# A change to a kernel

A Trainium2 kernel in raw Bass. Each change is traced through the code before it is run; then its result is given, and at the end why.

## The inputs

From the reference program:

~~~python
D_MODEL = 1024
BATCH = 1
SEQ = 512
DEPTH = 1
CHUNK = 64
EPS = 1e-6
D_RNN = 1024
RNN_BLOCKS = 8
RNN_BW = D_RNN // RNN_BLOCKS
CONV_W = 4
RG_C = 8.0
GLA_HEADS = 4
GLA_DK = 128
GLA_DV = 256
GLA_RANK = 16
GLA_TAU = 16.0
N_EXPERTS = 128
TOP_K = 8
D_EXPERT = 256
D_SHARED = 256
ROUTED_SCALE = 2.5
MOE_BLOCK = 64
IN_SPLITS = (D_RNN, D_RNN, GLA_HEADS * GLA_DK, GLA_HEADS * GLA_DK, GLA_HEADS * GLA_DV, GLA_HEADS * GLA_DV, GLA_RANK, D_MODEL, D_MODEL)
N_IN = 2 * D_RNN + 2 * GLA_HEADS * GLA_DK + 2 * GLA_HEADS * GLA_DV + GLA_RANK + 2 * D_MODEL
kernel_name = 'hybrid_rglru_gla_moe_adaln_encoder'
_drawn_inputs = setup_inputs
def setup_inputs(seed: int = 0) -> dict:
    key = jax.random.key(seed)
    ks = jax.random.split(key, 32)
    L, D = DEPTH, D_MODEL
    def nrm(k, shape, scale):
        return jax.random.normal(k, shape, jnp.float32) * scale
    def gain(k, shape):
        return 1.0 + 0.02 * jax.random.normal(k, shape, jnp.float32)
    a_pow = jax.random.uniform(ks[12], (L, D_RNN), jnp.float32, minval=0.9, maxval=0.999)
    a0 = a_pow ** (1.0 / RG_C)
    rg_lambda = jnp.log(a0) - jnp.log1p(-a0)
    return {
        'x': nrm(ks[0], (BATCH, SEQ, D), 1.0),
        'c': nrm(ks[1], (BATCH, D), 1.0),
        'ada_w': nrm(ks[2], (L, D, 6 * D), 0.5 * D ** -0.5),
        'ada_b': nrm(ks[3], (L, 6 * D), 0.02),
        'norm1_g': gain(ks[4], (L, D)),
        'w_in': nrm(ks[5], (L, D, N_IN), D ** -0.5),
        'conv_w': nrm(ks[6], (L, CONV_W, D_RNN), CONV_W ** -0.5),
        'conv_b': nrm(ks[7], (L, D_RNN), 0.02),
        'rg_wa': nrm(ks[8], (L, RNN_BLOCKS, RNN_BW, RNN_BW), RNN_BW ** -0.5),
        'rg_ba': nrm(ks[9], (L, D_RNN), 0.02),
        'rg_wx': nrm(ks[10], (L, RNN_BLOCKS, RNN_BW, RNN_BW), RNN_BW ** -0.5),
        'rg_bx': nrm(ks[11], (L, D_RNN), 0.02),
        'rg_lambda': rg_lambda,
        'gla_w_up': nrm(ks[13], (L, GLA_RANK, GLA_HEADS * GLA_DK), GLA_RANK ** -0.5),
        'gla_b_up': nrm(ks[14], (L, GLA_HEADS * GLA_DK), 0.02),
        'gla_norm_g': gain(ks[15], (L, GLA_HEADS, GLA_DV)),
        'w_branch_a': nrm(ks[16], (L, D_RNN, D), D_RNN ** -0.5),
        'w_branch_b': nrm(ks[17], (L, GLA_HEADS * GLA_DV, D), (GLA_HEADS * GLA_DV) ** -0.5),
        'w_out': nrm(ks[18], (L, D, D), D ** -0.5),
        'norm2_g': gain(ks[19], (L, D)),
        'router_w': nrm(ks[20], (L, D, N_EXPERTS), D ** -0.5),
        'router_b': nrm(ks[21], (L, N_EXPERTS), 0.01),
        'exp_w_gu': nrm(ks[22], (L, N_EXPERTS, D, 2 * D_EXPERT), D ** -0.5),
        'exp_w_down': nrm(ks[23], (L, N_EXPERTS, D_EXPERT, D), D_EXPERT ** -0.5),
        'shared_w_gu': nrm(ks[24], (L, D, 2 * D_SHARED), D ** -0.5),
        'shared_w_down': nrm(ks[25], (L, D_SHARED, D), D_SHARED ** -0.5),
        'final_g': gain(ks[26], (D,)),
    }
def setup_inputs(seed=0):
    import zlib
    import numpy as np
    out = dict(_drawn_inputs(seed))
    spreads = {}
    factors = {'norm1_g': 3.348,
     'rg_ba': 49.061,
     'rg_bx': 37.958,
     'gla_b_up': 7.915,
     'gla_norm_g': 22.325,
     'final_g': 7.63,
     'conv_b': 4.903,
     'norm2_g': 6.638,
     'router_b': 4.176}
    for name, (base, spread) in spreads.items():
        noise = np.random.default_rng([zlib.crc32(name.encode()), seed]).standard_normal(out[name].shape)
        drawn = base * np.exp(spread * noise) if base else spread * noise
        out[name] = __import__('jax').numpy.asarray(drawn.astype(out[name].dtype))
    for name, factor in factors.items():
        out[name] = (out[name] * factor).astype(out[name].dtype)
    return out
~~~

## The kernel

This version passes the check below. Parts that the changes do not touch are left out, as marked.

~~~python
from contextlib import ExitStack
import concourse.bass as bass
from concourse import mybir
ALU = mybir.AluOpType
ACT = mybir.ActivationFunctionType
F32 = mybir.dt.float32
F32R = mybir.dt.float32r
BF16 = mybir.dt.bfloat16
U32 = mybir.dt.uint32
AX_X = mybir.AxisListType.X
P = 128
T = 512
TT = T // P
D = 1024
KT = D // P
NC = 512
CHUNK = 64
NCHUNK = T // CHUNK
HEADS = 4
DK = 128
DV = 256
RANK = 16
RNN_BLOCKS = 8
CONV_W = 4
RG_C = 8.0
EPS = 1e-6
E = 128
TOP_K = 8
DE = 256
MOE_BLOCKS = (T * TOP_K - E) // P + E
UNROLL, SPAN = 3, 6
SPANS = -(-MOE_BLOCKS // (UNROLL * SPAN))
TABLE = SPANS * SPAN * UNROLL + UNROLL
ROUTED_SCALE = 2.5
BANKS = 8
CW, CB, BA, BX, LAM, GN, SH1, SC1, N1 = 0, 32, 40, 48, 56, 64, 72, 80, 88
VECS = 96
W_RX, W_RG, W_Q, W_K, W_V, W_OG, W_LR, W_GA, W_GB = 0, 1024, 2048, 2560, 3072, 4096, 5120, 5136, 6160
ADA_AFTER = {("ya", 0): (4, 5), ("ga", 1): (6, 7), ("ya", 1): (8, 9), ("out", 0): (10, 11)}
PIECES = 4
PK = KT // PIECES
SPLITS = 5
def plan():
    jobs = [("vectors", "dve")]
    jobs += [(("uT", k), "act") for k in range(6)]
    jobs += [("first_mods", "dve")]
    jobs += [(("uT", k), "act") for k in range(6, KT)]
    jobs += [("lr", "act")]
    jobs += [(("gate", t), "dve") for t in range(TT)]
    jobs += [(("v", n, t), "act") for n in range(2) for t in range(TT)]
    jobs += [(("rem", t), "act") for t in range(TT)]
# ... lines 52 to 66 left out
    for gate, y in (("gb", "yb"), ("ga", "ya")):
# ... lines 68 to 82 left out
def layer_program(nc, x, c, ada_w, ada_b, norm1_g, w_in, conv_w, conv_b, rg_wa, rg_ba, rg_wx, rg_bx,
# ... lines 84 to 86 left out
    J = {name: n for n, (name, _) in enumerate(jobs)}
    emptied_by = [engine for _, engine in jobs]
    emptied_n = [emptied_by[:n + 1].count(emptied_by[n]) for n in range(len(jobs))]
    with ExitStack() as ctx:
        def sb(name, shape, dt=F32, where=ctx):
            return where.enter_context(nc.sbuf_tensor(name, shape, dt))
        def sem(name):
            return ctx.enter_context(nc.semaphore(name))
        psum = ctx.enter_context(nc.psum_tensor("psum", [P, BANKS, NC], F32))
        u2_dram = nc.dram_tensor("u2_rows", (T, D), F32, kind="Internal").ap()
        sum_dram = nc.dram_tensor("expert_sum", (T + P, D), F32, kind="Internal").ap()
        x_tok = sb("x_tok", [P, TT, D])
# ... lines 99 to 109 left out
        mods = sb("mods", [P, 8, NC])
# ... lines 111 to 129 left out
        x_first = mods[:, :, :].rearrange("p (t a) n -> p t (a n)", a=2)
# ... lines 131 to 137 left out
        la = sb("la", [P, TT, NC], F32, mix)
# ... lines 139 to 200 left out
        sum_tok = u2T[:, :, :].rearrange("p (t a) n -> p t (a n)", a=2)
        moe.close()
        job_done = sem("job_done")
        act_emptied = sem("act_emptied")
        dve_emptied = sem("dve_emptied")
        act_own = sem("act_own")
        dve_own = sem("dve_own")
        pool_own = sem("pool_own")
        consts_ready = sem("consts_ready")
        x_in = sem("x_in")
        c_in = sem("c_in")
        small_in = sem("small_in")
        rows_in = sem("rows_in")
        piece_in = [sem(f"piece_in{p}") for p in range(PIECES)]
        pieces_done = sem("pieces_done")
        hi_ready = sem("hi_ready")
        split_used = sem("split_used")
        shared_in = [sem(f"shared_in{s}") for s in range(2)]
        gates_in = sem("gates_in")
# ... lines 220 to 229 left out
        mods_in = sem("mods_in")
# ... lines 231 to 287 left out
        def bank(name):
            return psum[:, J[name] % BANKS, :]
        def wait_job(eng, name):
            eng.wait_ge(job_done, J[name] + 1)
        def wait_emptied(eng, name):
            n = J[name]
            eng.wait_ge(act_emptied if emptied_by[n] == "act" else dve_emptied, emptied_n[n])
        class Own:
            def __init__(self, eng, s):
                self.eng, self.s, self.n = eng, s, 0
            def __call__(self, ins):
                self.n += 1
                ins.then_inc(self.s, 1)
            def settle(self):
                self.eng.wait_ge(self.s, self.n)
        wl = w_in[0]
        k_major = lambda w: w.rearrange("(k p) n -> p k n", p=P)
        ada = lambda i: (("ada", i), k_major(ada_w[0])[:, :, i * NC:(i + 1) * NC])
        of_w_in = lambda name, col, n: ((name, n), k_major(wl)[:, :, col + n * NC:col + (n + 1) * NC])
        chunks = [ada(i) for i in range(4)]
        chunks += [of_w_in(name, col, n) for name, col, parts in (("v", W_V, 2), ("k", W_K, 1), ("q", W_Q, 1), ("rx", W_RX, 2), ("rg", W_RG, 2), ("og", W_OG, 2))
                   for n in range(parts)]
        for gate, y, col, w in (("gb", "yb", W_GB, w_branch_b), ("ga", "ya", W_GA, w_branch_a)):
            for n in range(2):
                chunks += [of_w_in(gate, col, n)] + [ada(i) for i in ADA_AFTER.get((gate, n), ())]
                chunks += [((y, n), k_major(w[0])[:, :, n * NC:(n + 1) * NC])] + [ada(i) for i in ADA_AFTER.get((y, n), ())]
        for n in range(2):
            chunks += [(("out", n), k_major(w_out[0])[:, :, n * NC:(n + 1) * NC])] + [ada(i) for i in ADA_AFTER.get(("out", n), ())]
        C = {name: n for n, (name, _) in enumerate(chunks)}
        split_names = [name for name, _ in chunks if name[0] != "ada"]
        S = {name: n for n, name in enumerate(split_names)}
        def last_job(name):
            kind, n = name
            return (kind, n, TT - 1) if kind in ("v", "out") else (kind, 4 * n + 3)
        def raw(p):
            return ring[:, 0, PK * p:PK * p + PK]
        def place_of(name, p):
            return (PIECES * S[name] + p) % SPLITS
        def split_hi(act, name):
            for p in range(PIECES):
                act.wait_ge(piece_in[p], 16 * (C[name] + 1))
                before = PIECES * S[name] + p - SPLITS
                if before >= 0:
                    m, q = divmod(before, PIECES)
                    if q < PIECES - 1:
                        act.wait_ge(split_used, (PIECES - 1) * m + q + 1)
                    else:
                        wait_job(act, last_job(split_names[m]))
                act.activation(w_hi[:, place_of(name, p)], raw(p), ACT.Copy).then_inc(hi_ready, 1)
        def split_lo(dve, name):
            for p in range(PIECES):
                at = place_of(name, p)
                dve.wait_ge(hi_ready, PIECES * S[name] + p + 1)
                dve.tensor_tensor(w_lo[:, at], raw(p), w_hi[:, at].bitcast(F32), ALU.subtract).then_inc(pieces_done, 1)
# ... lines 342 to 347 left out
        x_rows = x[0].rearrange("(t p) d -> p t d", p=P)
        SMALL = 3
# ... lines 350 to 368 left out
        def _(sp):
            for n, (name, src) in enumerate(chunks):
                for p in range(PIECES):
                    if n:
                        sp.wait_ge(pieces_done, PIECES * (n - 1) + p + 1)
                    sp.dma_start(raw(p), src[:, PK * p:PK * p + PK]).then_inc(piece_in[p], 16)
            sp.wait_ge(pieces_done, PIECES * len(chunks))
            sp.dma_start(sgu_w, k_major(shared_w_gu[0])).then_inc(shared_in[0], 16)
            sp.wait_ge(m_split, KT)
            sp.dma_start(sdown_w, shared_w_down[0].rearrange("(j p) n -> p j n", p=P)).then_inc(shared_in[1], 16)
            wait_job(sp, ("out", 1, TT - 1))
            wait_emptied(sp, ("out", 1, TT - 1))
            sp.wait_ge(tables_ready, 1)
            def load_down(b, s, done=None):
                live = sp.value_load(live_of[0:1, bass.ds(b, 1)], min_val=0, max_val=1)
                with sp.If(live > 0):
                    e = sp.value_load(expert_of[0:1, bass.ds(b, 1)], min_val=0, max_val=E - 1)
                    fresh = sp.value_load(fresh_of[0:1, bass.ds(b, 1)], min_val=0, max_val=1)
                    order = sp.value_load(order_of[0:1, bass.ds(b, 1)], min_val=0, max_val=E)
                    place = order % UNROLL
                    if done is not None:
                        sp.wait_ge(y_psum, done)
                    sp.dma_start(w_dn[:, bass.ds(place, 1)].rearrange("p o j n -> p (o j) n"), expert_dn[bass.ds(e, 1)].rearrange("o p j n -> p (o j) n"),
                                 cond=fresh > 0, bounds_check="skip_entire_dma").then_inc(w_loaded[s], 16)
            def load_gu(b, first=False):
                fresh = sp.value_load(fresh_of[0:1, bass.ds(b, 1)], min_val=0, max_val=1)
                with sp.If(fresh > 0):
                    e = sp.value_load(expert_of[0:1, bass.ds(b, 1)], min_val=0, max_val=E - 1)
                    order = sp.value_load(order_of[0:1, bass.ds(b, 1)], min_val=0, max_val=E)
                    for p in range(PIECES):
                        if not first:
                            sp.wait_ge(gu_split, order * PIECES + p + 1)
                        sp.dma_start(gu_raw[:, PK * p:PK * p + PK], expert_gu[bass.ds(e, 1), :, PK * p:PK * p + PK].rearrange("o p k f -> p (o k) f")).then_inc(gu_in[p], 16)
            load_gu(0, first=True)
            load_down(0, 0)
            load_gu(1)
            load_down(1, 1)
            load_gu(2)
            load_down(2, 2)
            for i, s, b in live_blocks(sp, ask=False):
                load_gu(b + UNROLL)
                load_down(b + UNROLL, s, 2 * b + 4)
            sp.wait_ge(experts_done, 1)
            sp.dma_start(sum_tok, sum_dram[0:T].rearrange("(t p) d -> p t d", p=P)).then_inc(sum_in, 16)
            for t in range(TT):
                sp.wait_ge(out_ready, t + 1)
                sp.dma_start(out[0].rearrange("(t p) d -> p t d", p=P)[:, t], x_tok[:, t]).then_inc(stored, 16)
            sp.wait_ge(stored, 16 * TT)
        @block.gpsimd
        def _(pool):
            count = Own(pool, pool_own)
            def own(ins):
                count(ins)
                count.settle()
            own(pool.memset(ident[:], 0.0))
            own(pool.memset(ones[:], 1.0))
            own(pool.memset(ones_b[:], 1.0))
            own(pool.memset(later[:], 1.0))
            own(pool.memset(tri[:], 1.0))
            own(pool.memset(in_chunk[:], 0.0))
            own(pool.memset(eps[:], EPS))
            own(pool.memset(lrT, 1.0))
            own(pool.affine_select(ident[:], ident[:], [[-1, P]], ALU.not_equal, 1.0, base=0, channel_multiplier=1))
            own(pool.affine_select(later[:], later[:], [[-1, P]], ALU.is_gt, 0.0, base=0, channel_multiplier=1))
            own(pool.affine_select(tri[:], tri[:], [[1, P]], ALU.is_gt, 0.0, base=0, channel_multiplier=-1))
            own(pool.memset(in_chunk[0:CHUNK, 0:1], 1.0))
            own(pool.memset(in_chunk[CHUNK:P, 1:2], 1.0))
            own(pool.iota(iota_row[:], [[1, P]], base=0, channel_multiplier=0, allow_small_or_imprecise_dtypes=True))
            own(pool.iota(block_start[:], [[P, TABLE]], base=0, channel_multiplier=0, allow_small_or_imprecise_dtypes=True))
            own(pool.iota(dummy_row[:], [[0, 1]], base=T + 1, channel_multiplier=1, allow_small_or_imprecise_dtypes=True))
            own(pool.memset(later[CHUNK:P, 0:CHUNK], 0.0))
            pool.nop().then_inc(consts_ready, 1)
            wait_job(pool, ("out", 1, TT - 1))
            pool.memset(xg[:], 0.0).then_inc(xg_zero, 1)
            own(pool.iota(tok_cols[:, :, 0:1], [[0, TT], [0, 1]], base=1, channel_multiplier=1, allow_small_or_imprecise_dtypes=True))
            own(pool.iota(tok_cols[:, :, 1:2], [[P, TT], [0, 1]], base=0, channel_multiplier=0, allow_small_or_imprecise_dtypes=True))
            pool.nop().then_inc(xg_zero, 1)
            for t in range(2):
                pool.wait_ge(u2_out[t % 2], 32)
            pool.wait_ge(sum_started, 16)
            pool.wait_ge(xg_zero, 1)
            pool.dma_start(sum_dram[T:T + P], xg[:, 0]).then_inc(scattered, 16)
            pool.wait_ge(scattered, 16)
            pool.wait_ge(tables_ready, 1)
            def step(n):
                if not isinstance(n, int) or n > 0:
                    pool.wait_ge(step_done, n)
                pool.tensor_tensor(step_word[:], ones[0:1, 0:1], ones[0:1, 0:1], ALU.mult).then_inc(step_done, 1)
            def gather(b, s, n):
                pool.wait_ge(idx_ready, b + 1)
                step(n)
                pool.indirect_dma_start(xg[:, s], None, u2_dram, bass.IndirectOffsetOnAxis(row_idx[:, s], 0),
                                        bounds_check=T - 1, oob_is_err=False).then_inc(gathered[s], 16)
            gather(0, 0, 0)
            gather(1, 1, 1)
            for i, s, b in live_blocks(pool):
                pool.wait_ge(xT_psum, 2 * b + 2)
                gather(b + 2, (s + 2) % UNROLL, 2 * b + 2)
                pool.wait_ge(scattered, 16 * b + 16)
                pool.wait_ge(y_ready, 2 * b + 4)
                pool.wait_ge(add_ready, b + 1)
                step(2 * b + 3)
                pool.indirect_dma_start(sum_dram, bass.IndirectOffsetOnAxis(add_idx[:, s], 0), y_rows[:], None,
                                        compute_op=ALU.add, bounds_check=T + P - 1, oob_is_err=True).then_inc(scattered, 16)
            live_n = pool.value_load(live_count[0:1, 0:1], min_val=1, max_val=MOE_BLOCKS)
            pool.wait_ge(scattered, 16 * live_n + 16)
            pool.wait_ge(step_done, 2 * live_n + 2)
            pool.tensor_tensor(step_word[:], ones[0:1, 0:1], ones[0:1, 0:1], ALU.mult).then_inc(experts_done, 1)
        @block.scalar
        def _(act):
            own = Own(act, act_own)
            act.dma_start(c_col[:], c.rearrange("o (k p) -> p (o k)", p=P), allow_slow_non_contiguous=True).then_inc(c_in, 16)
            act.dma_start(x_first, x_rows).then_inc(x_in, 16)
            act.wait_ge(c_in, 16)
            act.activation(c_col[:], c_col[:], ACT.Silu).then_inc(c_ready, 1)
            act.dma_start(vec_rows[CW:CW + 32, :], conv_w[0].rearrange("j (k p) -> (j k) p", p=P)).then_inc(rows_in, 16)
            for at, v in ((CB, conv_b), (BA, rg_ba), (BX, rg_bx), (LAM, rg_lambda)):
                act.dma_start(vec_rows[at:at + 8, :], v.rearrange("o (k p) -> (o k) p", p=P)).then_inc(rows_in, 16)
            act.dma_start(vec_rows[GN:GN + 8, :], gla_norm_g[0].rearrange("h (k p) -> (h k) p", p=P)).then_inc(rows_in, 16)
            act.dma_start(vec_rows[SH1:SH1 + 16, :], ada_b[:, 0:2 * D].rearrange("o (k p) -> (o k) p", p=P)).then_inc(rows_in, 16)
            act.dma_start(vec_rows[N1:N1 + 8, :], norm1_g.rearrange("o (k p) -> (o k) p", p=P)).then_inc(rows_in, 16)
            act.dma_start(wlr[:], k_major(wl)[:, :, W_LR:W_LR + RANK]).then_inc(small_in, 16)
            act.dma_start(wup[0:RANK, :], gla_w_up[0]).then_inc(small_in, 16)
            act.dma_start(wup[RANK:RANK + 1, :], gla_b_up).then_inc(small_in, 16)
            act.wait_ge(x_in, 16)
            for t in range(TT):
                if t:
                    act.wait_ge(sums1, t)
                act.activation(tmp_tok[:, 0], x_first[:, t], ACT.Square, accum_out=stat[:, t:t + 1]).then_inc(sums1, 1)
            act.wait_ge(sums1, TT)
            act.wait_ge(consts_ready, 1)
            act.activation(rstd[:, 0:TT], stat[:, 0:TT], ACT.Sqrt, bias=eps[:], scale=1.0 / D).then_inc(roots1, 1)
            act.wait_ge(rstd_ready, 1)
            for t in range(TT):
                act.activation(x_first[:, t], x_first[:, t], ACT.Copy, scale=rstd[:, t:t + 1]).then_inc(xn_ready, 1)
            act.wait_ge(small_in, 16 * SMALL)
            act.activation(wlr_hi[:], wlr[:], ACT.Copy).then_inc(lr_split, 1)
# ... lines 506 to 519 left out
            for t in range(TT):
                wait_emptied(act, ("gate", t))
                own(act.activation(er[:, t], la[:, t], ACT.Abs))
                own.settle()
# ... lines 524 to 532 left out
            for n in range(2):
                for t in range(TT):
                    if t == TT - 1:
                        split_hi(act, (("v", 1), ("k", 0))[n])
                    wait_job(act, ("v", n, t))
                    act.activation(v_tok[:, t, n * NC:(n + 1) * NC], bank(("v", n, t)), ACT.Copy).then_inc(act_emptied, 1)
            for t in range(TT):
                act.wait_ge(la_ready, t + 1)
# ... lines 541 to 558 left out
            for h in range(HEADS):
                wait_job(act, ("ss", h))
                act.activation(la[:, h], bank(("ss", h)), ACT.Sqrt, bias=eps[:], scale=1.0 / DV).then_inc(act_emptied, 1)
            for n in range(2):
                split_hi(act, (("rx", 1), ("rg", 0))[n])
# ... lines 564 to 585 left out
            for j in range(KT):
                if j % 4 == 3:
                    split_hi(act, (("rg", 1), ("og", 0))[j // 4])
                wait_job(act, ("rg", j))
                if j < 4:
                    act.wait_ge(scan_done, j + 5)
                else:
                    act.wait_ge(gated, j - 3)
                act.activation(tmpT[:, j % 4], bank(("rg", j)), ACT.Gelu_apprx_tanh).then_inc(act_emptied, 1)
            act.wait_ge(scan_done, KT)
            act.dma_start(x_tok[:], x_rows).then_inc(x_in, 16)
            def head_hi(j):
                act.wait_ge(o_raw, j + 1)
                act.activation(o_hi[:, j], (t1, t2)[j % 2], ACT.Copy).then_inc(o_hi_ready, 1)
            for j in range(KT):
                if j % 4 == 3:
                    split_hi(act, (("og", 1), ("gb", 0))[j // 4])
                wait_job(act, ("og", j))
                if j >= 4:
                    act.wait_ge(o_raw, j - 3)
                else:
                    act.wait_ge(gated, j + 5)
                act.activation(tmpT[:, j % 4], bank(("og", j)), ACT.Silu).then_inc(act_emptied, 1)
# ... lines 609 to 611 left out
            for gate, y in (("gb", "yb"), ("ga", "ya")):
                for j in range(KT):
                    if j % 4 == 3:
                        split_hi(act, (y, j // 4))
                    wait_job(act, (gate, j))
                    if gate == "gb" and j < 4:
                        act.wait_ge(o_raw, j + 5)
                    elif j >= 4:
                        wait_emptied(act, (y, j - 4))
                    else:
                        wait_emptied(act, ("yb", j + 4))
                    act.activation(tmpT[:, j % 4], bank((gate, j)), ACT.Sigmoid).then_inc(act_emptied, 1)
                    if j == 3:
                        if gate == "ga":
                            act.wait_ge(hg_split, KT)
                            act.dma_start(mods[:].rearrange("p a n -> p (a n)"), ada_b[:, 4 * NC:12 * NC].broadcast_to([P, 8 * NC])).then_inc(mods_in, 16)
                        split_hi(act, (gate, 1))
                if gate == "gb":
                    split_hi(act, ("ga", 0))
                    wait_job(act, ("yb", KT - 1))
                    for j in range(KT):
                        act.wait_ge(gated, j + 1)
                        act.activation(o_hi[:, j], hgT[:, j], ACT.Copy).then_inc(hg_hi, 1)
            wait_job(act, ("ga", KT - 1))
            for j in range(KT):
                if j == 4:
# ... lines 638 to 641 left out
            act.wait_ge(h_res, TT)
            wait_emptied(act, ("ada", 11))
            act.dma_start(router[:], k_major(router_w[0])).then_inc(router_in, 16)
            act.dma_start(bias_row[:], router_b.broadcast_to([P, E])).then_inc(router_in, 16)
            for t in range(TT):
                act.wait_ge(h_res, TT + t + 1)
                act.activation(xT[:].rearrange("p k n -> p (k n)"), x_tok[:, t], ACT.Square, accum_out=stat[:, 4 + t:5 + t]).then_inc(sums2, 1)
                act.wait_ge(sums2, t + 1)
                act.activation(rstd[:, 4 + t:5 + t], stat[:, 4 + t:5 + t], ACT.Sqrt, bias=eps[:], scale=1.0 / D).then_inc(roots2, 1)
# ... lines 651 to 668 left out
            for n in range(2):
                for t in range(TT):
                    wait_job(act, ("sdown", n, t))
                    act.activation(sum_tok[:, t, n * NC:(n + 1) * NC], bank(("sdown", n, t)), ACT.Copy).then_inc(act_emptied, 1)
            wait_emptied(act, ("sdown", 1, TT - 1))
            act.dma_start(sum_dram[0:T].rearrange("(t p) d -> p t d", p=P), sum_tok).then_inc(sum_started, 16)
            def turned_rows(n):
                for g in range(2):
                    act.wait_ge(xT_psum, 2 * n + 1 + g)
                    act.activation(xT_hi[:, 4 * g:4 * g + 4], moe_bank(g).rearrange("p (k n) -> p k n", k=4), ACT.Copy).then_inc(xT_hi_ready, 1)
            def expert_hi(n):
                fresh = act.value_load(fresh_of[0:1, bass.ds(n, 1)], min_val=0, max_val=1)
                with act.If(fresh > 0):
                    order = act.value_load(order_of[0:1, bass.ds(n, 1)], min_val=0, max_val=E)
                    for p in range(PIECES):
                        act.wait_ge(gu_in[p], order * 16 + 16)
                        act.activation(gu_hi[:, bass.ds(order % 2, 1), PK * p:PK * p + PK].rearrange("p o k f -> p (o k) f"),
                                       gu_raw[:, PK * p:PK * p + PK], ACT.Copy).then_inc(gu_hi_ready, 1)
# ... lines 687 to 692 left out
            for i, s, b in live_blocks(act):
# ... lines 694 to 700 left out
                for g in range(2):
                    act.wait_ge(y_psum, 2 * b + 3 + g)
                    act.activation(y_rows[:, g * NC:(g + 1) * NC], moe_bank(Y0 + g), ACT.Copy, scale=row_w[:, s:s + 1]).then_inc(y_ready, 1)
            for t in range(TT):
                act.wait_ge(h2_res, t + 1)
                act.activation(xT[:].rearrange("p k n -> p (k n)"), x_tok[:, t], ACT.Square, accum_out=stat[:, t:t + 1]).then_inc(sums3, 1)
                act.wait_ge(sums3, t + 1)
                act.activation(rstd[:, t:t + 1], stat[:, t:t + 1], ACT.Sqrt, bias=eps[:], scale=1.0 / D).then_inc(roots3, 1)
        @block.vector
        def _(dve):
            own = Own(dve, dve_own)
            tt, ts, stt = dve.tensor_tensor, dve.tensor_scalar, dve.scalar_tensor_tensor
            def ada_sum(i, acc):
                c0 = C[("ada", i)]
                if i >= 6:
                    wait_job(dve, ("ada", i - 2))
                for p in range(PIECES):
                    dve.wait_ge(piece_in[p], 16 * (c0 + 1))
                    if p:
                        dve.wait_ge(pieces_done, PIECES * c0 + p)
                        own(stt(acc, raw(p)[:, 0], c_col[:, PK * p:PK * p + 1], acc, ALU.mult, ALU.add))
                    else:
                        own(ts(acc, raw(p)[:, 0], c_col[:, 0:1], None, ALU.mult))
                    own.settle()
                    stt(acc, raw(p)[:, 1], c_col[:, PK * p + 1:PK * p + 2], acc, ALU.mult, ALU.add).then_inc(pieces_done, 1)
            def ada_row(i, row):
                wait_job(dve, ("ada", i))
                tt(row, bank(("ada", i)), row, ALU.add).then_inc(dve_emptied, 1)
            dve.wait_ge(c_ready, 1)
            for i in range(4):
# ... lines 731 to 751 left out
            for t in range(TT):
                wait_job(dve, ("gate", t))
                dve.tensor_copy(la[:, t], bank(("gate", t))).then_inc(dve_emptied, 1)
            for t in range(TT):
                dve.wait_ge(log_ready, t + 1)
                stt(la[:, t], la[:, t], 0.0, er[:, t], ALU.min, ALU.subtract).then_inc(la_ready, 1)
            dve.wait_ge(sp_ready, 1)
            own(stt(sp4[:, 0:8], vec[:, LAM:LAM + 8], 0.0, sp4[:, 0:8], ALU.min, ALU.subtract))
# ... lines 760 to 830 left out
            def head_lo(j):
                dve.wait_ge(o_hi_ready, j + 1)
                tt(o_lo[:, j], (t1, t2)[j % 2], o_hi[:, j].bitcast(F32), ALU.subtract).then_inc(o_split, 1)
            for j in range(KT):
# ... lines 835 to 837 left out
                if j % 2 == 0:
                    wait_emptied(dve, ("ss", h))
                    own(dve.reciprocal(la[:, h], la[:, h]))
                    own.settle()
                own(stt(oT[:, j], oT[:, j], vec[:, GN + j:GN + j + 1], la[:, h], ALU.mult, ALU.mult))
                own.settle()
                wait_emptied(dve, ("og", j))
                if j >= 2:
                    dve.wait_ge(o_split, j - 1)
                tt((t1, t2)[j % 2], oT[:, j], tmpT[:, j % 4], ALU.mult).then_inc(o_raw, 1)
                if j:
                    head_lo(j - 1)
            head_lo(KT - 1)
            dve.wait_ge(o_split, KT)
            split_lo(dve, ("yb", 0))
            for j in range(KT):
                if j % 4 == 3:
                    split_lo(dve, (("gb", 1), ("ga", 0))[j // 4])
                if j == 4:
                    split_lo(dve, ("yb", 1))
                wait_emptied(dve, ("gb", j))
                wait_job(dve, ("yb", j))
                tt(mT[:, j], bank(("yb", j)), tmpT[:, j % 4], ALU.mult).then_inc(dve_emptied, 1)
            for j in range(KT):
                dve.wait_ge(hg_hi, j + 1)
                tt(o_lo[:, j], hgT[:, j], o_hi[:, j].bitcast(F32), ALU.subtract).then_inc(hg_split, 1)
            split_lo(dve, ("ya", 0))
            def merged_lo(j):
                dve.wait_ge(m_hi, j + 1)
                tt(uT_lo[:, j], mT[:, j], uT_hi[:, j].bitcast(F32), ALU.subtract).then_inc(m_split, 1)
            wait_emptied(dve, ("yb", KT - 1))
            for j in range(KT):
                wait_emptied(dve, ("ga", j))
                wait_job(dve, ("ya", j))
                if j:
                    dve.wait_ge(m_ready, j)
                tt(t1, bank(("ya", j)), tmpT[:, j % 4], ALU.mult).then_inc(dve_emptied, 1)
                wait_emptied(dve, ("ya", j))
                tt(mT[:, j], mT[:, j], t1, ALU.add).then_inc(m_ready, 1)
                if j % 4 < 2:
                    i = (4 if j < 4 else 8) + j % 4
                    ada_sum(i, la[:, i % 2])
                if j == 2:
                    split_lo(dve, ("ga", 1))
                if j == 3:
                    dve.wait_ge(mods_in, 16)
                    for i in (4, 5):
                        ada_row(i, mods[:, i - 4])
                    for i in (6, 7):
                        ada_sum(i, la[:, i % 2])
                    split_lo(dve, ("ya", 1))
                    for i in (6, 7):
                        ada_row(i, mods[:, i - 4])
                    for m in range(4):
                        merged_lo(m)
                if j == 6:
                    split_lo(dve, ("out", 0))
                    for m in range(4, 7):
                        merged_lo(m)
            merged_lo(7)
            for i in (8, 9):
                ada_row(i, mods[:, i - 4])
            for n in range(2):
                for t in range(TT):
                    if (n, t) == (0, TT - 1):
                        split_lo(dve, ("out", 1))
                    wait_job(dve, ("out", n, t))
                    if n == 0 and t == 0:
                        dve.wait_ge(m_ready, KT)
                        dve.wait_ge(x_in, 32)
                    if n or t:
                        dve.wait_ge(h_res, TT * n + t)
                    tt(t1, bank(("out", n, t)), mods[:, n], ALU.mult).then_inc(dve_emptied, 1)
                    wait_emptied(dve, ("out", n, t))
                    tt(x_tok[:, t, n * NC:(n + 1) * NC], x_tok[:, t, n * NC:(n + 1) * NC], t1, ALU.add).then_inc(h_res, 1)
                    if n == 0 and t < 2:
                        ada_sum(10 + t, la[:, t])
                if n == 0:
                    for i in (10, 11):
                        ada_row(i, mods[:, i - 4])
            dve.wait_ge(n2_in, 16)
            own(stt(row_a[:], mods[:, 4:6].rearrange("p a n -> p (a n)"), 1.0, row_a[:], ALU.add, ALU.mult))
            own.settle()
            for t in range(TT):
                dve.wait_ge(roots2, t + 1)
                own(dve.reciprocal(rstd[:, 4 + t:5 + t], rstd[:, 4 + t:5 + t]))
                own.settle()
                if t >= 2:
                    wait_job(dve, ("u2T", t - 2, 1))
                    dve.wait_ge(u2_out[t % 2], 16 * (t // 2))
                own(stt(tmp_tok[:, t % 2], x_tok[:, t], rstd[:, 4 + t:5 + t], row_a[:], ALU.mult, ALU.mult))
                own.settle()
                tt(tmp_tok[:, t % 2], tmp_tok[:, t % 2], mods[:, 2:4].rearrange("p a n -> p (a n)"), ALU.add).then_inc(u2_ready, 1)
            dve.wait_ge(router_in, 32)
            for t in range(TT):
# ... lines 933 to 1009 left out
            def pick_rows(n):
                e = dve.value_load(expert_of[0:1, bass.ds(n, 1)], min_val=0, max_val=E - 1)
                if not isinstance(n, int) or n:
                    dve.wait_ge(idx_psum, n)
                for t in range(TT):
                    own_loop = ts(pick[:, t], iota_row[:], block_start[:, bass.ds(n, 1)], slot[:, t, bass.ds(e, 1)], ALU.add, ALU.is_equal)
                    own_loop.then_inc(pick_ready, 1)
                dve.tensor_copy(pick_cols[:, :, 2:5], w3[:, :, bass.ds(e, 1), :].rearrange("p t o w -> p t (o w)")).then_inc(pick_ready, 1)
            def find_rows(n, s):
                dve.wait_ge(idx_psum, n + 1)
                dve.tensor_copy(got[:, 0:5], moe_bank(IDX)[:, 0:5]).then_inc(found, 1)
                dve.wait_ge(found, 4 * n + 1)
                stt(got[:, 5:6], got[:, 0:1], -1.0, got[:, 1:2], ALU.add, ALU.add).then_inc(found, 1)
                dve.wait_ge(found, 4 * n + 2)
                stt(got[:, 6:7], got[:, 5:6], 0.0, dummy_row[:], ALU.is_lt, ALU.mult).then_inc(found, 1)
                stt(row_w[:, s:s + 1], got[:, 2:3], got[:, 3:4], got[:, 4:5], ALU.add, ALU.add).then_inc(found, 1)
                dve.wait_ge(found, 4 * n + 4)
                tt(row_idx[:, s], got[:, 5:6], got[:, 6:7], ALU.add).then_inc(idx_ready, 1)
            def rows_lo(n):
                for g in range(2):
                    dve.wait_ge(xT_hi_ready, 2 * n + 1 + g)
                    tt(xT_lo[:, 4 * g:4 * g + 4], moe_bank(g).rearrange("p (k n) -> p k n", k=4), xT_hi[:, 4 * g:4 * g + 4].bitcast(F32), ALU.subtract).then_inc(xT_ready, 1)
            def expert_lo(n):
                fresh = dve.value_load(fresh_of[0:1, bass.ds(n, 1)], min_val=0, max_val=1)
                with dve.If(fresh > 0):
                    order = dve.value_load(order_of[0:1, bass.ds(n, 1)], min_val=0, max_val=E)
                    for p in range(PIECES):
                        dve.wait_ge(gu_hi_ready, order * PIECES + p + 1)
                        at = (slice(None), bass.ds(order % 2, 1), slice(PK * p, PK * p + PK))
                        tt(gu_lo[at].rearrange("p o k f -> p (o k) f"), gu_raw[:, PK * p:PK * p + PK],
                           gu_hi[at].rearrange("p o k f -> p (o k) f").bitcast(F32), ALU.subtract).then_inc(gu_split, 1)
# ... lines 1041 to 1063 left out
            for t in range(TT):
                own2 = tt(sum_tok[:, t], sum_tok[:, t], g2_row, ALU.mult)
                own(own2)
                own.settle()
                tt(x_tok[:, t], x_tok[:, t], sum_tok[:, t], ALU.add).then_inc(h2_res, 1)
            dve.wait_ge(fg_in, 16)
            for t in range(TT):
                dve.wait_ge(roots3, t + 1)
                own(dve.reciprocal(rstd[:, t:t + 1], rstd[:, t:t + 1]))
                own.settle()
                stt(x_tok[:, t], x_tok[:, t], rstd[:, t:t + 1], row_a[:], ALU.mult, ALU.mult).then_inc(out_ready, 1)
        @block.tensor
        def _(pe):
            def start_job(name):
                n = J[name]
                if n >= BANKS:
                    wait_emptied(pe, jobs[n - BANKS][0])
            def end_job(ins):
                ins.then_inc(job_done, 1)
            def product(name, lhs, rhs, dst=None, tiles=KT):
                start_job(name)
                dst = bank(name) if dst is None else dst
                for k in range(tiles):
                    mm = pe.matmul(dst, lhs(k), rhs(k), start=(k == 0), stop=(k == tiles - 1))
                end_job(mm)
            def turn(name, src, tiles):
                start_job(name)
                for i, k in enumerate(tiles):
                    mm = pe.transpose(bank(name)[:, i * P:(i + 1) * P], src(k), ident[:])
                end_job(mm)
# ... lines 1094 to 1109 left out
            def feature_major(name, acts_hi=uT_hi, acts_lo=uT_lo):
                split_jobs(name, [(name[0], j) for j in range(4 * name[1], 4 * name[1] + 4)], acts_hi, acts_lo, False)
            def token_major(name, names, acts_hi=uT_hi, acts_lo=uT_lo):
                split_jobs(name, names, acts_hi, acts_lo, True)
            def ada_product(i, acc):
                start_job(("ada", i))
                pe.wait_ge(pieces_done, PIECES * C[("ada", i)] + PIECES)
                end_job(pe.matmul(bank(("ada", i)), ones[:], acc, start=True, stop=True))
            pe.wait_ge(consts_ready, 1)
# ... lines 1119 to 1121 left out
            def turn_tokens(k):
                start_job(("uT", k))
                for t in range(TT):
                    if k == 0:
                        pe.wait_ge(xn_ready, t + 1)
                    mm = pe.transpose(bank(("uT", k))[:, t * P:(t + 1) * P], x_first[:, t, k * P:(k + 1) * P], ident[:])
                end_job(mm)
# ... lines 1129 to 1131 left out
            for i in range(4):
                pe.wait_ge(pieces_done, PIECES * C[("ada", i)] + PIECES)
                for m in range(4):
                    at = 4 * i + m
# ... lines 1136 to 1148 left out
                product(("gate", t), lambda k: lrT[0:RANK + 1, t * P:(t + 1) * P], lambda k: wup[0:RANK + 1, :], tiles=1)
# ... lines 1150 to 1190 left out
                    for i, name in enumerate(("ra", "ri")):
                        product((name, j), lambda k: gate_w[:, i, j], lambda k: xr[:, j % 4], tiles=1)
            for name in ("rg", "og"):
                for n in range(2):
                    feature_major((name, n))
            for gate, y in (("gb", "yb"), ("ga", "ya")):
                for n in range(2):
                    feature_major((gate, n))
                    for i in ADA_AFTER.get((gate, n), ()):
                        ada_product(i, la[:, i % 2])
                    pe.wait_ge(o_split if y == "yb" else hg_split, KT)
                    feature_major((y, n), o_hi, o_lo)
                    for i in ADA_AFTER.get((y, n), ()):
                        ada_product(i, la[:, i % 2])
            pe.wait_ge(m_split, KT)
            for n in range(2):
                token_major(("out", n), [("out", n, t) for t in range(TT)])
                for i in ADA_AFTER.get(("out", n), ()):
                    ada_product(i, la[:, i % 2])
            for t in range(TT):
                pe.wait_ge(u2_ready, t + 1)
                for g in range(2):
                    turn(("u2T", t, g), lambda k: tmp_tok[:, t % 2, k * P:(k + 1) * P], range(4 * g, 4 * g + 4))
            pe.wait_ge(router_in, 32)
            for t in range(TT):
                wait_emptied(pe, ("u2T", t, 1))
                product(("router", t), lambda k: u2T[:, k, t * P:(t + 1) * P], lambda k: router[:, k], dst=bank(("router", t))[:, 0:E])
            pe.wait_ge(shared_in[0], 16)
# ... lines 1219 to 1240 left out
            def find(n):
                pe.wait_ge(pick_ready, 5 * n + 5)
                if not isinstance(n, int) or n:
                    pe.wait_ge(idx_ready, n)
                for t in range(TT):
                    mm = pe.matmul(moe_bank(IDX)[:, 0:5], pick[:, t], pick_cols[:, t], start=(t == 0), stop=(t == TT - 1))
                mm.then_inc(idx_psum, 1)
            def turn_rows(n, s, uses, tiles=range(KT)):
                pe.wait_ge(gathered[s], uses)
                for k in tiles:
                    mm = pe.transpose(moe_bank(k // 4)[:, (k % 4) * P:(k % 4 + 1) * P], xg[:, s, bass.ds(k, P, KT)], ident[:])
                    if k % 4 == 3:
                        mm.then_inc(xT_psum, 1)
# ... lines 1254 to 1286 left out
_INS = ["x", "c", "ada_w", "ada_b", "norm1_g", "w_in", "conv_w", "conv_b", "rg_wa", "rg_ba", "rg_wx", "rg_bx",
        "rg_lambda", "gla_w_up", "gla_b_up", "gla_norm_g", "w_branch_a", "w_branch_b", "w_out", "norm2_g",
        "router_w", "router_b", "exp_w_gu", "exp_w_down", "shared_w_gu", "shared_w_down", "final_g"]
def kernel(**inputs):
# ... lines 1291 to 1296 left out
    for name in _INS:
        a = _np.ascontiguousarray(inputs[name])
        arrays[f"in_{name}"] = a
        args.append(nc.dram_tensor(f"in_{name}", a.shape, _mybir.dt.from_np(a.dtype), kind="ExternalInput").ap())
    result = nc.dram_tensor("result", (1, T, D), _mybir.dt.float32, kind="ExternalOutput").ap()
# ... lines 1302 to 1305 left out
~~~

## The check

Each version is built for the chip and then run in the instruction-level simulator with its race detector on. The run must end, and the outputs must be finite and agree with the reference within bounds. A version can fail by a data race, a semaphore race, a deadlock, NaN or inf, wrong values, a read of memory that it has not written, or a refusal by the build. The simulator fills memory that was never written with NaN and refuses most reads of bytes that still belong to an earlier tile. The race detector takes semaphore waits and drains, with what follows from them, as order. Queue order serves between TensorE's matmuls and transposes, except in the row-tile case below; on another engine it does not order a compute instruction's write after an earlier compute instruction's read, whatever the distance. It also counts as data races, when nothing orders them, two engines on one PSUM bank and 32-partition quadrant, reads included; two matmuls from different row tiles of one tiling mode into one bank and quadrant; and two Pool instructions in which different Q7 cores both read or both write the same 16 partitions, the cores being counted from each operand's start partition. A wait on an engine's compute instruction covers its earlier compute instructions. Most reads of SBUF or PSUM bytes last written under another tensor's name are refused, padding included.

## Change 1, to the kernel above

~~~diff
--- before.py
+++ after.py
@@ -36,7 +36,8 @@
 CW, CB, BA, BX, LAM, GN, SH1, SC1, N1 = 0, 32, 40, 48, 56, 64, 72, 80, 88
 VECS = 96
 W_RX, W_RG, W_Q, W_K, W_V, W_OG, W_LR, W_GA, W_GB = 0, 1024, 2048, 2560, 3072, 4096, 5120, 5136, 6160
-ADA_AFTER = {("ya", 0): (4, 5), ("ga", 1): (6, 7), ("ya", 1): (8, 9), ("out", 0): (10, 11)}
+SUM_AFTER = {("gb", 0): (4, 5), ("gb", 1): (6, 7), ("ya", 0): (8,), ("ga", 1): (9, 10), ("out", 0): (11,)}
+ADA_AFTER = {("ga", 0): (4, 5, 6, 7), ("ya", 0): (8,), ("ga", 1): (9, 10), ("out", 0): (11,)}
 PIECES = 4
 PK = KT // PIECES
 SPLITS = 5
@@ -207,7 +208,8 @@
         dve_own = sem("dve_own")
         pool_own = sem("pool_own")
         consts_ready = sem("consts_ready")
-        x_in = sem("x_in")
+        x_in = [sem(f"x_in{t}") for t in range(TT)]
+        x_again = sem("x_again")
         c_in = sem("c_in")
         small_in = sem("small_in")
         rows_in = sem("rows_in")
@@ -309,10 +311,10 @@
                    for n in range(parts)]
         for gate, y, col, w in (("gb", "yb", W_GB, w_branch_b), ("ga", "ya", W_GA, w_branch_a)):
             for n in range(2):
-                chunks += [of_w_in(gate, col, n)] + [ada(i) for i in ADA_AFTER.get((gate, n), ())]
-                chunks += [((y, n), k_major(w[0])[:, :, n * NC:(n + 1) * NC])] + [ada(i) for i in ADA_AFTER.get((y, n), ())]
+                chunks += [of_w_in(gate, col, n)] + [ada(i) for i in SUM_AFTER.get((gate, n), ())]
+                chunks += [((y, n), k_major(w[0])[:, :, n * NC:(n + 1) * NC])] + [ada(i) for i in SUM_AFTER.get((y, n), ())]
         for n in range(2):
-            chunks += [(("out", n), k_major(w_out[0])[:, :, n * NC:(n + 1) * NC])] + [ada(i) for i in ADA_AFTER.get(("out", n), ())]
+            chunks += [(("out", n), k_major(w_out[0])[:, :, n * NC:(n + 1) * NC])] + [ada(i) for i in SUM_AFTER.get(("out", n), ())]
         C = {name: n for n, (name, _) in enumerate(chunks)}
         split_names = [name for name, _ in chunks if name[0] != "ada"]
         S = {name: n for n, name in enumerate(split_names)}
@@ -478,9 +480,10 @@
         def _(act):
             own = Own(act, act_own)
             act.dma_start(c_col[:], c.rearrange("o (k p) -> p (o k)", p=P), allow_slow_non_contiguous=True).then_inc(c_in, 16)
-            act.dma_start(x_first, x_rows).then_inc(x_in, 16)
             act.wait_ge(c_in, 16)
             act.activation(c_col[:], c_col[:], ACT.Silu).then_inc(c_ready, 1)
+            for t in range(TT):
+                act.dma_start(x_first[:, t], x_rows[:, t]).then_inc(x_in[t], 16)
             act.dma_start(vec_rows[CW:CW + 32, :], conv_w[0].rearrange("j (k p) -> (j k) p", p=P)).then_inc(rows_in, 16)
             for at, v in ((CB, conv_b), (BA, rg_ba), (BX, rg_bx), (LAM, rg_lambda)):
                 act.dma_start(vec_rows[at:at + 8, :], v.rearrange("o (k p) -> (o k) p", p=P)).then_inc(rows_in, 16)
@@ -490,8 +493,8 @@
             act.dma_start(wlr[:], k_major(wl)[:, :, W_LR:W_LR + RANK]).then_inc(small_in, 16)
             act.dma_start(wup[0:RANK, :], gla_w_up[0]).then_inc(small_in, 16)
             act.dma_start(wup[RANK:RANK + 1, :], gla_b_up).then_inc(small_in, 16)
-            act.wait_ge(x_in, 16)
-            for t in range(TT):
+            for t in range(TT):
+                act.wait_ge(x_in[t], 16)
                 if t:
                     act.wait_ge(sums1, t)
                 act.activation(tmp_tok[:, 0], x_first[:, t], ACT.Square, accum_out=stat[:, t:t + 1]).then_inc(sums1, 1)
@@ -593,7 +596,7 @@
                     act.wait_ge(gated, j - 3)
                 act.activation(tmpT[:, j % 4], bank(("rg", j)), ACT.Gelu_apprx_tanh).then_inc(act_emptied, 1)
             act.wait_ge(scan_done, KT)
-            act.dma_start(x_tok[:], x_rows).then_inc(x_in, 16)
+            act.dma_start(x_tok[:], x_rows).then_inc(x_again, 16)
             def head_hi(j):
                 act.wait_ge(o_raw, j + 1)
                 act.activation(o_hi[:, j], (t1, t2)[j % 2], ACT.Copy).then_inc(o_hi_ready, 1)
@@ -712,8 +715,8 @@
             tt, ts, stt = dve.tensor_tensor, dve.tensor_scalar, dve.scalar_tensor_tensor
             def ada_sum(i, acc):
                 c0 = C[("ada", i)]
-                if i >= 6:
-                    wait_job(dve, ("ada", i - 2))
+                if i >= 8:
+                    wait_job(dve, ("ada", i - 4))
                 for p in range(PIECES):
                     dve.wait_ge(piece_in[p], 16 * (c0 + 1))
                     if p:
@@ -849,11 +852,15 @@
                     head_lo(j - 1)
             head_lo(KT - 1)
             dve.wait_ge(o_split, KT)
+            for i in SUM_AFTER[("gb", 0)]:
+                ada_sum(i, la[:, i % 4])
             split_lo(dve, ("yb", 0))
             for j in range(KT):
                 if j % 4 == 3:
                     split_lo(dve, (("gb", 1), ("ga", 0))[j // 4])
                 if j == 4:
+                    for i in SUM_AFTER[("gb", 1)]:
+                        ada_sum(i, la[:, i % 4])
                     split_lo(dve, ("yb", 1))
                 wait_emptied(dve, ("gb", j))
                 wait_job(dve, ("yb", j))
@@ -865,6 +872,9 @@
             def merged_lo(j):
                 dve.wait_ge(m_hi, j + 1)
                 tt(uT_lo[:, j], mT[:, j], uT_hi[:, j].bitcast(F32), ALU.subtract).then_inc(m_split, 1)
+            dve.wait_ge(mods_in, 16)
+            for i in ADA_AFTER[("ga", 0)]:
+                ada_row(i, mods[:, i - 4])
             wait_emptied(dve, ("yb", KT - 1))
             for j in range(KT):
                 wait_emptied(dve, ("ga", j))
@@ -874,19 +884,18 @@
                 tt(t1, bank(("ya", j)), tmpT[:, j % 4], ALU.mult).then_inc(dve_emptied, 1)
                 wait_emptied(dve, ("ya", j))
                 tt(mT[:, j], mT[:, j], t1, ALU.add).then_inc(m_ready, 1)
-                if j % 4 < 2:
-                    i = (4 if j < 4 else 8) + j % 4
-                    ada_sum(i, la[:, i % 2])
+                if j == 1:
+                    for i in SUM_AFTER[("ya", 0)]:
+                        ada_sum(i, la[:, i % 4])
                 if j == 2:
                     split_lo(dve, ("ga", 1))
                 if j == 3:
-                    dve.wait_ge(mods_in, 16)
-                    for i in (4, 5):
+                    for i in ADA_AFTER[("ya", 0)]:
                         ada_row(i, mods[:, i - 4])
-                    for i in (6, 7):
-                        ada_sum(i, la[:, i % 2])
+                    for i in SUM_AFTER[("ga", 1)]:
+                        ada_sum(i, la[:, i % 4])
                     split_lo(dve, ("ya", 1))
-                    for i in (6, 7):
+                    for i in ADA_AFTER[("ga", 1)]:
                         ada_row(i, mods[:, i - 4])
                     for m in range(4):
                         merged_lo(m)
@@ -895,8 +904,6 @@
                     for m in range(4, 7):
                         merged_lo(m)
             merged_lo(7)
-            for i in (8, 9):
-                ada_row(i, mods[:, i - 4])
             for n in range(2):
                 for t in range(TT):
                     if (n, t) == (0, TT - 1):
@@ -904,16 +911,17 @@
                     wait_job(dve, ("out", n, t))
                     if n == 0 and t == 0:
                         dve.wait_ge(m_ready, KT)
-                        dve.wait_ge(x_in, 32)
+                        dve.wait_ge(x_again, 16)
                     if n or t:
                         dve.wait_ge(h_res, TT * n + t)
                     tt(t1, bank(("out", n, t)), mods[:, n], ALU.mult).then_inc(dve_emptied, 1)
                     wait_emptied(dve, ("out", n, t))
                     tt(x_tok[:, t, n * NC:(n + 1) * NC], x_tok[:, t, n * NC:(n + 1) * NC], t1, ALU.add).then_inc(h_res, 1)
-                    if n == 0 and t < 2:
-                        ada_sum(10 + t, la[:, t])
+                    if n == 0 and t == 0:
+                        for i in SUM_AFTER[("out", 0)]:
+                            ada_sum(i, la[:, i % 4])
                 if n == 0:
-                    for i in (10, 11):
+                    for i in ADA_AFTER[("out", 0)]:
                         ada_row(i, mods[:, i - 4])
             dve.wait_ge(n2_in, 16)
             own(stt(row_a[:], mods[:, 4:6].rearrange("p a n -> p (a n)"), 1.0, row_a[:], ALU.add, ALU.mult))
@@ -1197,16 +1205,16 @@
                 for n in range(2):
                     feature_major((gate, n))
                     for i in ADA_AFTER.get((gate, n), ()):
-                        ada_product(i, la[:, i % 2])
+                        ada_product(i, la[:, i % 4])
                     pe.wait_ge(o_split if y == "yb" else hg_split, KT)
                     feature_major((y, n), o_hi, o_lo)
                     for i in ADA_AFTER.get((y, n), ()):
-                        ada_product(i, la[:, i % 2])
+                        ada_product(i, la[:, i % 4])
             pe.wait_ge(m_split, KT)
             for n in range(2):
                 token_major(("out", n), [("out", n, t) for t in range(TT)])
                 for i in ADA_AFTER.get(("out", n), ()):
-                    ada_product(i, la[:, i % 2])
+                    ada_product(i, la[:, i % 4])
             for t in range(TT):
                 pe.wait_ge(u2_ready, t + 1)
                 for g in range(2):
~~~

### Trace

1. The diff, hunk by hunk.
 - `SUM_AFTER` is new and `ADA_AFTER` changes: chunk order now follows the first, PE products the second.
 - `x_in` becomes four semaphores, and `x_again` is new.
 - `chunks` is built from `SUM_AFTER`, so the indices C change.
 - ACT: the `x_first` load splits into four DMAs issued after Silu, the wait moves into the loop, and the `x_tok` reload counts on `x_again`.
 - DVE `ada_sum`: the wait becomes `i >= 8`, job `i - 4`.
 - DVE: sums 4,5 and 6,7 move to the yb phase, rows 4..7 go before the ya loop, and 8..11 move; slots become `la[:, i % 4]`.
 - PE: `la[:, i % 4]`.

2. Chunk order. From gb0 on, SP loads gb0, ada4, ada5, yb0, gb1, ada6, ada7, yb1, ga0, ya0, ada8, ga1, ada9, ada10, ya1, out0, ada11, out1. Does DVE consume in that order? The one ring needs it, because SP waits `pieces_done` ≥ 4(n-1)+p+1. DVE runs sums 4,5, then split yb0. At j=3 it splits gb1. At j=4 it runs sums 6,7 and splits yb1. At j=7 it splits ga0, and after the loop ya0. In the ya loop, j=1 runs sum 8, j=2 splits ga1, j=3 runs sums 9,10 and splits ya1, and j=6 splits out0. In the out loop, t=0 runs sum 11 and t=3 splits out1. The two orders agree one for one, each ada in 0..11 once.

3. Job order. `plan` is partly left out; the printed PE loops give gb0-3, yb0-3, gb4-7, yb4-7, ga0-3, ada4-7, ya0-3, ada8, ga4-7, ada9, ada10, ya4-7, out(0,0..3), ada11, out(1,0..3). `emptied_n` counts DVE jobs in that order. DVE increments yb0-7, rows 4-7 (before ya0), ya0-3, row 8 and rows 9,10 (inside j=3, after the `tt` on ya3), ya4-7, out(0,·), row 11, out(1,·). The counts match, so `wait_emptied` still means the named job.

4. Banks, eight jobs back. ada4..7 need yb4..7 emptied; ya0..3 need ga0..3; ada8 needs ada4; ga4..7 need ada5, ada6, ada7, ya0. Then ada9 and ada10 need ya1 and ya2; ya4..7 need ya3, ada8, ga4, ga5. out(0,·) needs ga6, ga7, ada9, ada10; ada11 needs ya4; out(1,0) needs ya5. All these are released by work that does not need the waiting job, subject to the cycles tested next.

5. Can rows 4..7 before the ya loop deadlock? DVE stands at `dve.wait_ge(mods_in, 16)`. ACT issues that DMA at ga j=3, after `split_hi(ya,0)`, job ga3, emptied yb7 and `hg_split` 8. DVE has passed yb7, the `hg_split` loop and `split_lo(ya,0)`. ya0's hi pieces need job yb7 and `split_used` for the first three ga0 pieces, which PE consumes once ga0 is split at j=7. PE goes from ga(0) to ada4..7 without a wait on `hg_split`, and their sums finished in the yb phase. No cycle.

6. Does ya j=3 stall? Row 8 waits job ada8: PE has done ya(0), and sum 8 ended at j=1. Sums 9,10 need ga1 pieces released at j=2; ACT's `split_hi(ga,1)` follows its mods DMA and needs job ga3 and ya0 pieces used. `split_lo(ya,1)` needs ACT at ga j=7; before that ACT needs ga4..6 and emptied ya0..2, all done, since ga4..7 start on ada5..7 and ya0 emptied. Rows 9,10 wait PE after ga(1), whose products start on ya1 and ya2 emptied. merged_lo(0..3) needs `m_hi`; the visible code gives m_ready 4 by then, and ACT's ga7 needs only ya3 emptied. ACT lines 638-641 are left out. No cycle in the printed lines.

7. The yb phase. Sums 4,5 wait for pieces freed by gb0's split. ACT's `split_hi(yb,0)` at gb j=3 waits for a chunk behind ada5, and DVE reaches the sums without that. At j=4, sums 6,7 follow gb1; ACT's `split_hi(yb,1)` at gb j=7 needs gb4..6 and emptied yb0..2, already signalled. This runs through.

8. Is `la[:, 0:4]` free at sum 4? Last earlier use: ACT's Sqrt into `la[:, h]`, awaited by `wait_emptied(dve, ("ss", h))`, then the reciprocal and the `stt` into oT, each settled; j=7 covers la[:, 3]. Sums 4..7 take four separate slots. Sum 8 reuses slot 0 and waits job ada4; 9, 10 and 11 wait 5, 6 and 7. Inside a sum, `own.settle()` separates the first write from the second, and `pieces_done` ≥ 4c0+p separates pieces. PE reads after `pieces_done` 4C+4. The Trainium skill says the DVE drain does not make a same-engine read after write safe; here semaphores carry it.

9. Could la[:, 2:4] share bytes with something live in the later phases? Allocation lines are partly left out. During the og loop la[:, 3] was live together with t1, t2, tmpT, oT, o_hi and o_lo, so those do not overlap it. `router` loads after `wait_emptied(act, ("ada", 11))`, and row 11 remains the last DVE ada job, so every la read by PE precedes it. `sgu_w` loads after the last `pieces_done`, which does not wait for product 11; its backing is hidden, and the earlier version had the same exposure on slots 0 and 1. No printed line shows an overlap.

10. mods rows. The DMA covers all eight before `mods_in`; rows i-4 run 0..7 once each. Reads of mods[:, 0:2] in the out loop follow a `wait_emptied` on a later DVE job. `row_a` reads rows 4 and 5, written at ya j=3, behind `wait_emptied` out(1,3). Row 7 is covered the same way.

11. x loads. Each `x_in[t]` has one DMA and a wait at 16, before Square reads `x_first[:, t]`. The Trainium skill warns that two DMAs in flight on one semaphore can satisfy a wait early; one semaphore per slot avoids that. The later Copy runs after all four. `x_again` has one increment, and DVE waits 16 before touching `x_tok`. Silu still follows `c_in`. Moving the loads after Silu blocks nothing, because c's DMA is independent.

12. Weighing. No ordering, count or value fault appears. The riskiest access is sum 8's overwrite of la[:, 0], closed by `wait_job(dve, ("ada", i - 4))`; next is the wait on `mods_in` ahead of ya, which step 5 closes. What remains uncertain lies in left-out lines: `plan`, `split_jobs` and the allocations. A pass is forecast.

Verdict before the run: it passes the check (chance of passing: 88 in 100).

### Result

The version passed the check.

## Why change 1 passed

A near version deadlocked:

~~~text
DeadlockException: Deadlock detected!
simulate(): machine quiescent with 13 timeline(s) still parked — deadlock:
  Core 0: DVE waits for an instruction of its own.
  The program has branches, so an instruction said to be still to come may never run.
  Core 0: DVE is stuck at I-3515 (TensorTensor, kernel.py:883): dve_emptied (Sem102) is 43 and must be >= 47. DVE I-3518 (TensorTensor, kernel.py:731) would add 1, but comes 2 instructions after this wait, on the same engine; 31 more instructions would add to it.
[cut]
~~~

From that version to this one:

~~~diff
--- before.py
+++ after.py
@@ -873,4 +873,7 @@
                 dve.wait_ge(m_hi, j + 1)
                 tt(uT_lo[:, j], mT[:, j], uT_hi[:, j].bitcast(F32), ALU.subtract).then_inc(m_split, 1)
+            dve.wait_ge(mods_in, 16)
+            for i in ADA_AFTER[("ga", 0)]:
+                ada_row(i, mods[:, i - 4])
             wait_emptied(dve, ("yb", KT - 1))
             for j in range(KT):
@@ -882,8 +885,4 @@
                 wait_emptied(dve, ("ya", j))
                 tt(mT[:, j], mT[:, j], t1, ALU.add).then_inc(m_ready, 1)
-                if j == 0:
-                    dve.wait_ge(mods_in, 16)
-                    for i in ADA_AFTER[("ga", 0)]:
-                        ada_row(i, mods[:, i - 4])
                 if j == 1:
                     for i in SUM_AFTER[("ya", 0)]:
~~~

The place that could break is the count behind `wait_emptied`. `emptied_n[n]` is `emptied_by[:n + 1].count(emptied_by[n])`, so a wait on a DVE job demands as many increments as there are DVE jobs up to it in job order. DVE must therefore empty its jobs in that order, or a wait can hang on increments it has yet to issue, or pass on another job's increment. This rule comes from the code.

With `("ga", 0): (4, 5, 6, 7)`, PE issues the products for ada 4 to 7 after ga 0 to 3 and before ya 0. So `wait_emptied(dve, ("ya", 0))` counts those four rows. The passing version runs `ada_row` for 4 to 7 ahead of the ya loop, and every later row also falls in job order: 8, 9 and 10 at `j == 3`, 11 after `out` 0.

The near version ran rows 4 to 7 at `j == 0`, after `wait_emptied(dve, ("ya", j))`. Its message shows DVE stuck at I-3515 with `dve_emptied` at 43 where 47 is needed: exactly the four missing rows. I-3518, which would add the next 1, comes two instructions later on the same engine. The hoisted lines put those four increments first; the `mods_in` wait moves with them, and ACT's DMA for it does not depend on a ya job.

The trace in hindsight. Step 3 decided it: "rows 4-7 (before ya0)" and "`wait_emptied` still means the named job". It did not spell out the self-wait that the wrong position causes; step 5 tested only whether the early `mods_in` wait can be met and the products for those rows can run.

Step 6 is false in "ACT's ga7 needs only ya3 emptied". At `j == 7` ACT first runs `split_hi(act, (y, j // 4))`, then `wait_job(act, (gate, j))`, then the ya 3 wait. The verdict stands, since those are met.

The bank list in step 4 and the chunk order in step 2 recount correctly. Steps 3, 6 and 9 rested partly on left-out lines (`plan`, `m_hi`, allocations). The pass settles those doubts for this simulator run; a chip run was not run.

To carry over. When jobs are reordered in a kernel whose waits count an engine's earlier jobs, check that this engine performs its increments in the new job order, above all before any wait it makes on its own later job.
